# A change to a kernel

A Trainium2 kernel in Tile for eight cores. Each change is traced through the code before it is run; then its result is given, and at the end why.

## The inputs

From the reference program:

~~~python
D_MODEL = 2048
BATCH = 1
SEQ = 256
DEPTH = 1
N_META = 16
POOL_WIDTH = 1024
POOL_GROUPS = 4
POOL_WINDOWS = (2, 4, 8, 16)
POOL_GC = POOL_WIDTH // POOL_GROUPS
CONV_WIDTH = 1024
CONV_K = 3
N_BRANCH = 2
IN_COLS = POOL_WIDTH + 3 * CONV_WIDTH + N_BRANCH * D_MODEL
PEER_HEADS = 8
PEER_QDIM = 256
PEER_HALF = PEER_QDIM // 2
N_KEYS = 128
N_EXPERTS = N_KEYS * N_KEYS
PEER_TOPK = 16
PEER_BLOCK = 128
DN_ALPHA = (2.0 * DEPTH) ** 0.25
DN_BETA = (8.0 * DEPTH) ** -0.25
LN_EPS = 1e-5
kernel_name = "hybrid_pool_shortconv_peer_deepnorm_block"
_drawn_inputs = setup_float32
def setup_float32(seed: int = 0) -> dict:
    key = jax.random.key(0)
    ks = jax.random.split(key, 24)
    f32 = jnp.float32
    L = DEPTH
    def nrm(k, shape, scale):
        return jax.random.normal(k, shape, f32) * scale
    return {
        "x": nrm(ks[0], (BATCH, SEQ, D_MODEL), 1.0),
        "meta_tokens": nrm(ks[1], (N_META, D_MODEL), 1.0),
        "ln_in_g": 1.0 + nrm(ks[2], (D_MODEL,), 0.02),
        "ln_in_b": nrm(ks[3], (D_MODEL,), 0.02),
        "w_in": nrm(ks[4], (L, D_MODEL, IN_COLS), D_MODEL ** -0.5),
        "pool_w": nrm(ks[5], (L, POOL_GROUPS, POOL_GC, POOL_GC), POOL_GC ** -0.5),
        "pool_scale": 1.0 + nrm(ks[6], (L, POOL_WIDTH), 0.02),
        "pool_proj": nrm(ks[7], (L, POOL_WIDTH, D_MODEL), POOL_WIDTH ** -0.5),
        "conv_w": nrm(ks[8], (L, CONV_K, 1, CONV_WIDTH), CONV_K ** -0.5),
        "conv_b": nrm(ks[9], (L, CONV_WIDTH), 0.02),
        "conv_proj": nrm(ks[10], (L, CONV_WIDTH, D_MODEL), CONV_WIDTH ** -0.5),
        "w_out": nrm(ks[11], (L, D_MODEL, D_MODEL), DN_BETA * D_MODEL ** -0.5),
        "ln1_g": 1.0 + nrm(ks[12], (L, D_MODEL), 0.02),
        "ln1_b": nrm(ks[13], (L, D_MODEL), 0.02),
        "peer_wq": nrm(ks[14], (L, D_MODEL, PEER_HEADS * PEER_QDIM), D_MODEL ** -0.5),
        "peer_keys_1": nrm(ks[15], (L, PEER_HEADS, N_KEYS, PEER_HALF), PEER_HALF ** -0.5),
        "peer_keys_2": nrm(ks[16], (L, PEER_HEADS, N_KEYS, PEER_HALF), PEER_HALF ** -0.5),
        "expert_u": nrm(ks[17], (L, N_EXPERTS, D_MODEL), D_MODEL ** -0.5),
        "expert_v": nrm(ks[18], (L, N_EXPERTS, D_MODEL), DN_BETA * PEER_HEADS ** -0.5),
        "ln2_g": 1.0 + nrm(ks[19], (L, D_MODEL), 0.02),
        "ln2_b": nrm(ks[20], (L, D_MODEL), 0.02),
    }
def setup_float32(seed=0):
    import zlib
    import numpy as np
    out = dict(_drawn_inputs(seed))
    spreads = {}
    factors = {'meta_tokens': 3.034,
     'pool_scale': 6.683,
     'conv_b': 6.623,
     'ln2_g': 8.5,
     'ln2_b': 8.361,
     'ln_in_b': 3.259}
    for name, (base, spread) in spreads.items():
        noise = np.random.default_rng([zlib.crc32(name.encode()), seed]).standard_normal(out[name].shape)
        drawn = base * np.exp(spread * noise) if base else spread * noise
        out[name] = __import__('jax').numpy.asarray(drawn.astype(out[name].dtype))
    for name, factor in factors.items():
        out[name] = (out[name] * factor).astype(out[name].dtype)
    return out
def setup_inputs():
    return {k: jnp.asarray(v).astype(jnp.bfloat16) for k, v in setup_float32(0).items()}
~~~

## The kernel

This version passes the check below.

~~~python
import math
from contextlib import ExitStack
import ml_dtypes
import numpy as np
from concourse import bass, mybir
BF = mybir.dt.bfloat16
F32 = mybir.dt.float32
U32 = mybir.dt.uint32
AF = mybir.ActivationFunctionType
ALU = mybir.AluOpType
ALL8 = ("core_a", "core_b", "hbm")
GROUPS = [list(range(8))]
ALPHA = 2.0 ** 0.25
EPS = 1e-5
def input_shard_spec():
    return {
        "pool_proj": (None, None, ALL8),
        "conv_w": (None, None, None, ALL8),
        "conv_b": (None, ALL8),
        "conv_proj": (None, None, ALL8),
        "w_out": (None, None, ALL8),
        "ln1_g": (None, ALL8),
        "ln1_b": (None, ALL8),
        "peer_wq": (None, None, ALL8),
        "peer_keys_1": (None, ALL8, None, None),
        "peer_keys_2": (None, ALL8, None, None),
        "expert_u": (None, ALL8, None),
        "expert_v": (None, ALL8, None),
    }
class InOrder:
    def __init__(self, tc, engine):
        self._tc, self._engine = tc, engine
    def __getattr__(self, name):
        f = getattr(self._engine, name)
        def call(*args, **kwargs):
            ins = f(*args, **kwargs)
            return self._tc.keep_in_program_order(ins)
        return call
class Chained:
    def __init__(self, engine, order):
        self._engine, self._order, self._last = engine, order, None
    def then(self, ins):
        if self._last is not None:
            self._order(ins, self._last, sync=False)
        self._last = ins
        return ins
    def __getattr__(self, name):
        f = getattr(self._engine, name)
        return lambda *args, **kwargs: self.then(f(*args, **kwargs))
def _consts():
    c = np.zeros((128, 1320), np.float32)
    p = np.arange(128)
    m = np.arange(128)
    c[:, 0:128] = np.arange(128)[None, :]
    c[:, 128:144] = np.arange(16)[None, :]
    c[:, 144:152] = p[:, None] // 16 == np.arange(8)[None, :]
    c[:, 152:168] = p[:, None] % 16 == np.arange(16)[None, :]
    c[0:8, 168:296] = np.arange(8)[:, None] == m[None, :] % 8
    for dc in range(8):
        c[:, 296 + 128 * dc:424 + 128 * dc] = (p[:, None] % 16 == m[None, :] // 8) & (m[None, :] % 8 == dc)
    return c.astype(ml_dtypes.bfloat16)
def _pool_coef():
    t = np.zeros((8, 128, 4), np.float32)
    for r in range(8):
        g = r // 2
        t[r, :, g] = 1.0 / (2, 4, 8, 16)[g]
    return t
def kernel(tc, ins, outs):
    nc = tc.nc
    P = 128
    x = ins["x"][0]
    meta = ins["meta_tokens"]
    w_in = ins["w_in"][0].rearrange("(k p) c -> p k c", p=P)
    const_d = nc.inline_tensor(_consts(), name="consts_tab")
    pcoef_d = nc.inline_tensor(_pool_coef(), name="pool_coef_tab")
    with (
        tc.sbuf_pool(name="one", bufs=1) as one,
        tc.sbuf_pool(name="blk", bufs=18) as blkp,
        tc.sbuf_pool(name="ut", bufs=6) as utp,
        tc.sbuf_pool(name="un", bufs=3) as unp,
        tc.sbuf_pool(name="ag", bufs=4) as agp,
        tc.sbuf_pool(name="wk", bufs=2) as wk,
        tc.sbuf_pool(name="rp", bufs=6) as rp,
        tc.psum_pool(name="mm", bufs=4) as mmp,
        tc.psum_pool(name="tp", bufs=2) as tpp,
        tc.psum_pool(name="sm", bufs=2) as smp,
    ):
        V, A, T, S = (InOrder(tc, e) for e in (nc.vector, nc.scalar, nc.tensor, nc.sync))
        def blk(name, shape):
            return blkp.tile(shape, BF, name=name, tag="blk")
        def mm(name, shape, dt=F32):
            return mmp.tile(shape, dt, name=name, tag="mm")
        def tp(name, shape, dt=BF):
            return tpp.tile(shape, dt, name=name, tag="tp")
        def sm(name, shape, dt=F32):
            return smp.tile(shape, dt, name=name, tag="sm")
        def order(inst, dep, sync=True):
            tc.add_manual_dep(
                inst.ins, dep.ins.name,
                mybir.DependencyInfo(mybir.DependencyClass.Sync if sync else mybir.DependencyClass.NoSync,
                                     mybir.DependencyReason.DATA), reason="issue order")
        class Exchanges:
            def __init__(self):
                self.open_ = None
            def group(self, outs, n):
                self.close()
                self.open_ = ExitStack()
                self.cc = self.open_.enter_context(tc.collective(replica_groups=GROUPS, shared_outs=outs, sems=n))
                self.free = list(self.cc.sems)
            def close(self):
                if self.open_ is not None:
                    self.open_.close()
            def send(self, dst, src, acquire=None, **pattern):
                sem = self.free.pop(0)
                inc = self.cc.remote_dma_broadcast_einops(dst, src, remote_sem=sem, **pattern)
                G.then(self.cc.last_trigger)
                self.cc.wait_inc(sem, inc, acquire=[dst if acquire is None else acquire])
            def mark(self):
                n = nc.gpsimd.nop()
                order(n, self.cc.last_trigger, sync=False)
                return n
        ex_ = Exchanges()
        G = Chained(nc.gpsimd, order)
        cb16 = one.tile([P, 1320], BF, name="cb16")
        mt = one.tile([P, 256], BF, name="mt")
        A.dma_start(out=mt[:], in_=meta.rearrange("p (f n) -> (p f) n", f=8))
        xt = [blk(f"x{i}", [P, 2048]) for i in range(2)]
        def load_x(eng, i, h):
            hs = slice(h * 1024, (h + 1) * 1024)
            eng.dma_start(out=xt[i][:, hs], in_=x[i * P:(i + 1) * P, hs])
        load_x(S, 0, 0)
        load_x(A, 0, 1)
        load_x(S, 1, 0)
        load_x(S, 1, 1)
        prow = one.tile([32, P], BF, name="prow")
        nc.gpsimd.dma_start(out=prow[0:16, :], in_=ins["ln_in_g"].rearrange("(k p) -> k p", p=P))
        nc.gpsimd.dma_start(out=prow[16:32, :], in_=ins["ln_in_b"].rearrange("(k p) -> k p", p=P))
        pid = nc.sync.partition_id()
        mhalf = one.tile([P, 1], F32, name="mhalf")
        V.memset(mhalf[:], -0.5)
        act0 = one.tile([P, 1], F32, name="act0")
        A.square(act0[:], mhalf[:])
        heat = one.tile([P, 256], BF, name="heat")
        V.memset(heat[:], 0.0)
        hot0 = mm("hot", [P, 256])
        def warm(n, place=None):
            hot = place("hot", [P, 256]) if place else hot0
            for _ in range(n):
                T.matmul(hot[:], lhsT=heat[:, 0:P], rhs=heat[:], start=True, stop=True)
        epst = one.tile([P, 1], F32, name="epst")
        V.memset(epst[:], EPS / (ALPHA * ALPHA))
        blk8t = one.tile([P, 16, 8], F32, name="blk8t")
        blk8 = blk8t[:].rearrange("p a b -> p (a b)")
        V.memset(blk8t[:], 0.125)
        nc.gpsimd.affine_select(blk8t[:], blk8t[:], pattern=[[-8, 16], [0, 8]], compare_op=ALU.is_ge, fill=0.0,
                                base=0, channel_multiplier=1)
        nc.gpsimd.affine_select(blk8t[:], blk8t[:], pattern=[[8, 16], [0, 8]], compare_op=ALU.is_ge, fill=0.0,
                                base=7, channel_multiplier=-1)
        idt = one.tile([P, P], BF, name="idt")
        ident = idt[:]
        V.memset(ident, 0.0)
        nc.gpsimd.affine_select(ident, ident, pattern=[[-1, P]], compare_op=ALU.not_equal, fill=1.0,
                                base=0, channel_multiplier=1)
        loads = []
        def windowed(inst, w):
            if len(loads) >= w:
                order(inst, loads[-w])
            loads.append(inst)
        def w_cols(name, off, width, parts=1):
            t = blk(name, [P, 16, width])
            n = 16 // parts
            return t, [lambda j=j: S.dma_start(
                out=t[:, j * n:(j + 1) * n, :], in_=w_in[:, j * n:(j + 1) * n, bass.ds(pid * width + off, width)])
                for j in range(parts)]
        w_zc, l_zc = w_cols("w_zc", 3072, 128, 2)
        w_zh, l_zh = w_cols("w_zh", 1024, 128, 2)
        w_zb, l_zb = w_cols("w_zb", 2048, 128)
        w_a, l_a = w_cols("w_a", 0, 128)
        for f in (l_zc[0], l_zh[0], l_zc[1], l_zh[1]):
            f()
        qrow = one.tile([16, P], BF, name="qrow")
        S.dma_start(out=qrow[0:8, :], in_=ins["pool_scale"][0].rearrange("(k p) -> k p", p=P))
        S.dma_start(out=qrow[8:11, :], in_=ins["conv_w"][0].rearrange("k o p -> (k o) p"))
        S.dma_start(out=qrow[11:12, :], in_=ins["conv_b"][:, :])
        for j, nm in enumerate(("ln1_g", "ln1_b")):
            for n in range(2):
                S.dma_start(out=qrow[12 + 2 * j + n:13 + 2 * j + n, :],
                                  in_=ins[nm].rearrange("o (m n) -> o n m", n=2)[:, n])
        l_zb[0]()
        l_a[0]()
        pcoef = one.tile([P, 4], F32, name="pcoef")
        S.dma_start(out=pcoef[:], in_=pcoef_d[bass.ds(pid, 1), :, :].rearrange("a p c -> (a p) c"))
        wg = []
        for j in range(2):
            halves = []
            for kh in range(2):
                t = blk(f"wg{j}{kh}", [P, 8, 256])
                windowed(S.dma_start(
                    out=t[:], in_=w_in[:, kh * 8:(kh + 1) * 8, bass.ds(pid * 256 + 4096 + j * 2048, 256)]), 3)
                halves.append(t)
            wg.append(halves)
        cp = blk("cp", [P, 8, 256])
        windowed(S.dma_start(out=cp[:], in_=ins["conv_proj"][0].rearrange("(k p) n -> p k n", p=P)), 3)
        pw = blk("pw", [P, 8, 256])
        windowed(S.dma_start(out=pw[:], in_=ins["pool_w"][0].rearrange("g (t p) j -> p (g t) j", p=P)), 3)
        pp = blk("pp", [P, 8, 256])
        windowed(S.dma_start(out=pp[:], in_=ins["pool_proj"][0].rearrange("(k p) n -> p k n", p=P)), 3)
        wo = []
        wov = ins["w_out"][0].rearrange("(k p) n -> p k n", p=P)
        for kh in range(2):
            t = blk(f"wo{kh}", [P, 8, 256])
            windowed(S.dma_start(out=t[:], in_=wov[:, kh * 8:(kh + 1) * 8, :]), 3)
            wo.append(t)
        ev = ins["expert_v"][0]
        uv = ins["expert_u"][0].rearrange("(t b j) (a m) -> t a j b m", b=8, j=32, a=4)
        vt = []
        def load_v(i, gate=None):
            t = blk("vt", [P, 2048])
            d = S.dma_start(out=t[:], in_=ev[i * P:(i + 1) * P, :])
            if gate is not None:
                order(d, gate)
            windowed(d, 3)
            vt.append(t)
        uT = []
        stage = {}
        def load_u(t, gate=None):
            un = unp.tile([P, 8, 512], BF, name="un", tag="un")
            for a in range(4):
                d = S.dma_start(out=un[32 * a:32 * a + 32, :, :], in_=uv[t, a])
                if gate is not None:
                    order(d, gate)
                windowed(d, 5)
            stage[t] = un
        def flip_u(i):
            t, h = i // 2, i % 2
            ut = utp.tile([P, 8, 4, 32, 2], BF, name="utt", tag="ut")
            src = stage[t][:, 4 * h:4 * h + 4, :].bitcast(F32).rearrange("p b (i k) -> p k b i", k=8)
            V.transpose(ut[:].rearrange("p k b j q -> p k b (j q)").bitcast(F32), src)
            uT.append(ut)
        def u_lhs(i, c):
            if i < 2:
                return uT[i][:, c, :]
            return uT[i][:, c // 2, :, :, c % 2].rearrange("p b j -> p (b j)")
        g2r = one.tile([8, 2, 256], BF, name="g2r")
        for j, nm in enumerate(("ln2_g", "ln2_b")):
            S.dma_start(out=g2r[:, j, :], in_=ins[nm][0].rearrange("(d n) -> d n", d=8))
        iota = cb16[:, 0:128]
        io16b = cb16[:, 128:144]
        band = cb16[:, 144:152]
        eye16 = cb16[:, 152:168]
        sel4 = cb16[0:8, 168:296]
        sel = cb16[:, 296:1320].rearrange("p (d m) -> p d m", d=8)
        mv = one.tile([P, 3, 2], F32, name="mv")
        e2 = one.tile([P, 3], F32, name="e2")
        sums = one.tile([P, 2, 2, 2], F32, name="sums")
        rs = one.tile([P, 3], F32, name="rs")
        nmean = one.tile([P, 3], F32, name="nmean")
        junk = rp.tile([P, 1024], BF, name="junk", tag="r")
        junkv = rp.tile([P, 1024], BF, name="junkv", tag="r")
        def row_sums(i, h):
            src = xt[i][:, h * 1024:(h + 1) * 1024]
            V.tensor_scalar(junkv[:], src, 1.0, 0.0, op0=ALU.mult, op1=ALU.add,
                                    accum_out=sums[:, i, h, 0:1])
            A.activation(junk[:], src, AF.Square, accum_out=sums[:, i, h, 1:2])
        def bn(t, nq, w, col):
            st = wk.tile([P, nq, 6], F32, name=f"st{col}", bufs=1)
            for q in range(nq):
                V.bn_stats(st[:, q, :], t[:, q * w:(q + 1) * w])
            V.bn_aggr(mv[:, col, :], st[:].rearrange("p a b -> p (a b)"))
        def e2_of(col):
            V.scalar_tensor_tensor(e2[:, col:col + 1], mv[:, col, 0:1], mv[:, col, 0:1], mv[:, col, 1:2],
                                           op0=ALU.mult, op1=ALU.add)
        def apply_ln(t, col, eng):
            eng.tensor_scalar(t, t, nmean[:, col:col + 1], rs[:, col:col + 1], op0=ALU.add, op1=ALU.mult)
        def stats(i):
            a, b = sums[:, i, 0, :], sums[:, i, 1, :]
            V.tensor_scalar(nmean[:, i:i + 1], a[:, 0:1], b[:, 0:1], -1.0 / 2048, op0=ALU.add, op1=ALU.mult)
            V.tensor_scalar(e2[:, i:i + 1], a[:, 1:2], b[:, 1:2], 1.0 / 2048, op0=ALU.add, op1=ALU.mult)
            V.scalar_tensor_tensor(e2[:, i:i + 1], nmean[:, i:i + 1], nmean[:, i:i + 1], e2[:, i:i + 1],
                                   op0=ALU.mult, op1=ALU.subtract)
            V.tensor_scalar(e2[:, i:i + 1], e2[:, i:i + 1], -1.0, 0.0, op0=ALU.mult, op1=ALU.max)
            V.tensor_scalar(e2[:, i:i + 1], e2[:, i:i + 1], EPS, None, op0=ALU.add)
            G.tensor_tensor(rs[:, i:i + 1], e2[:, i:i + 1], mhalf[:], op=ALU.pow)
        pcol = one.tile([P, 32], F32, name="pcol")
        g_in, b_in = pcol[:, 0:16], pcol[:, 16:32]
        row_sums(0, 0)
        bn(mt, 1, 256, 2)
        V.scalar_tensor_tensor(mv[:, 2, 1:2], mv[:, 2, 0:1], mv[:, 2, 0:1], mv[:, 2, 1:2],
                               op0=ALU.mult, op1=ALU.add)
        warm(18)
        ms_ps = sm("ms_ps", [P, 2])
        T.matmul(ms_ps[:], lhsT=blk8, rhs=mv[:, 2, :], start=True, stop=True)
        row_sums(0, 1)
        row_sums(1, 0)
        V.tensor_copy(mv[:, 2, :], ms_ps[:])
        G.tensor_scalar_mul(nmean[:, 2:3], mv[:, 2, 0:1], -1.0)
        G.tensor_tensor(e2[:, 2:3], nmean[:, 2:3], nmean[:, 2:3], op=ALU.mult)
        G.tensor_tensor(e2[:, 2:3], mv[:, 2, 1:2], e2[:, 2:3], op=ALU.subtract)
        G.tensor_scalar(e2[:, 2:3], e2[:, 2:3], 0.0, EPS, op0=ALU.max, op1=ALU.add)
        stats(0)
        row_sums(1, 1)
        nmr = one.tile([P, 1], F32, name="nmr")
        G.tensor_tensor(nmr[:], nmean[:, 0:1], rs[:, 0:1], op=ALU.mult)
        G.tensor_tensor(rs[:, 2:3], e2[:, 2:3], mhalf[:], op=ALU.pow)
        apply_ln(mt[:], 2, G)
        A.activation(xt[0][:, 1024:2048], xt[0][:, 1024:2048], AF.Identity, bias=nmr[:], scale=rs[:, 0:1])
        apply_ln(xt[0][:, 0:1024], 0, V)
        warm(29)
        pcol_ps = sm("pcol_ps", [P, 32], BF)
        T.transpose(pcol_ps[:], prow[0:32, :], ident[0:32, 0:32])
        stats(1)
        V.tensor_copy(pcol[:], pcol_ps[:])
        apply_ln(xt[1][:, 0:1024], 1, V)
        apply_ln(xt[1][:, 1024:2048], 1, V)
        hT = agp.tile([P, 16, 272], BF, name="hT", tag="ag")
        br = agp.tile([P, 8, 2, 256], BF, name="br", tag="ag")
        ma = agp.tile([P, 2, 8, 2, P], BF, name="ma", tag="ag")
        ha = agp.tile([P, 2, 16, P], BF, name="ha", tag="ag")
        st_r = one.tile([P, 2, 8, 6], F32, name="st_r")
        ex_.group([br[:], ma[:], ha[:], st_r[:]], 8)
        zc_ps = mm("zc_ps", [P, 272])
        zh_ps = mm("zh_ps", [P, 272])
        def proj_k(ps, w, k, lo):
            T.matmul(ps[:, lo:272], lhsT=w[:, k, :], rhs=hT[:, k, lo:272], start=(k == 0), stop=(k == 15))
        turned = []
        def turn_x(i, k4):
            if i == 0:
                turned.append((tp if k4 < 2 else mm)("hT_ps", [P, 4, 256], BF))
            for j in range(4):
                k = k4 * 4 + j
                T.transpose(turned[k4][:, j, i * P:(i + 1) * P], xt[i][:, k * P:(k + 1) * P], ident)
        mT_ps = sm("mT_ps", [P, 2, P], BF)
        turn_x(0, 0)
        turn_x(0, 1)
        warm(6)
        turn_x(0, 2)
        turn_x(0, 3)
        for h in range(2):
            T.transpose(mT_ps[:, h, :], mt[:, h * P:(h + 1) * P], ident)
        for h in range(2):
            v = hT[:, h:16:2, 0:16]
            V.tensor_tensor(v, mT_ps[:, h, :].rearrange("p (r f) -> p f r", f=8),
                                    g_in[:, h:16:2].unsqueeze(2).to_broadcast([P, 8, 16]), op=ALU.mult)
            G.tensor_tensor(v, v, b_in[:, h:16:2].unsqueeze(2).to_broadcast([P, 8, 16]), op=ALU.add)
        for k4 in range(4):
            turn_x(1, k4)
        for k4 in (0, 1, 3, 2):
            for j in range(4):
                k = k4 * 4 + j
                src = turned[k4][:, j, :]
                if k4 in (1, 2):
                    V.tensor_scalar(hT[:, k, 16:272], src, g_in[:, k:k + 1], b_in[:, k:k + 1],
                                    op0=ALU.mult, op1=ALU.add)
                else:
                    A.activation(hT[:, k, 16:272], src, AF.Identity, bias=b_in[:, k:k + 1], scale=g_in[:, k:k + 1])
        for k in range(16):
            proj_k(zc_ps, w_zc, k, 14)
            proj_k(zh_ps, w_zh, k, 14)
        h_own = one.tile([P, 2, 256], BF, name="h_own")
        S.dma_start(out=h_own[:], in_=hT[:, bass.ds(pid * 2, 2), 16:272])
        un0 = []
        def load_nat(i, gate=None):
            t = blk("un0", [P, 2048])
            d = S.dma_start(out=t[:], in_=ins["expert_u"][0][i * P:(i + 1) * P, :])
            if gate is not None:
                order(d, gate)
            windowed(d, 3)
            un0.append(t)
        def proj(name, w, lo):
            ps = mm(name, [P, 272])
            for k in range(16):
                T.matmul(ps[:, lo:272], lhsT=w[:, k, :], rhs=hT[:, k, lo:272],
                                 start=(k == 0), stop=(k == 15))
            return ps
        zc = rp.tile([P, 272], F32, name="zc", tag="r")
        A.copy(zc[:, 14:272], zc_ps[:, 14:272])
        zb_ps = proj("zb_ps", w_zb, 16)
        qcol_ps = sm("qcol_ps", [P, 16], BF)
        T.transpose(qcol_ps[:], qrow[:], ident[0:16, 0:16])
        qcol = one.tile([P, 16], F32, name="qcol")
        V.tensor_copy(qcol[:], qcol_ps[:])
        pscale, cw, cb = qcol[:, 0:8], qcol[:, 8:11], qcol[:, 11:12]
        g1, b1 = qcol[:, 12:14], qcol[:, 14:16]
        z = rp.tile([P, 272], F32, name="z", tag="r")
        V.tensor_mul(z[:, 14:272], zh_ps[:, 14:272], zc[:, 14:272])
        cv = rp.tile([P, 256], F32, name="cv", tag="r")
        V.tensor_scalar(cv[:], z[:, 14:270], cw[:, 0:1], cb[:], op0=ALU.mult, op1=ALU.add)
        V.scalar_tensor_tensor(cv[:], z[:, 15:271], cw[:, 1:2], cv[:], op0=ALU.mult, op1=ALU.add)
        V.scalar_tensor_tensor(cv[:], z[:, 16:272], cw[:, 2:3], cv[:], op0=ALU.mult, op1=ALU.add)
        pay = one.tile([P, 2, 256], BF, name="pay")
        V.tensor_mul(pay[:, 0, :], zb_ps[:, 16:272], cv[:])
        a_ps = proj("a_ps", w_a, 0)
        av = rp.tile([P, 272], F32, name="av", tag="r")
        A.copy(av[:], a_ps[:])
        s2 = rp.tile([P, 272], F32, name="s2", tag="r")
        s4 = rp.tile([P, 272], F32, name="s4", tag="r")
        acc = rp.tile([P, 256], F32, name="acc", tag="r")
        V.tensor_add(s2[:, 1:272], av[:, 1:272], av[:, 0:271])
        V.scalar_tensor_tensor(acc[:], s2[:, 16:272], pcoef[:, 0:1], av[:, 16:272],
                                       op0=ALU.mult, op1=ALU.subtract)
        V.tensor_add(s4[:, 3:272], s2[:, 3:272], s2[:, 1:270])
        V.scalar_tensor_tensor(acc[:], s4[:, 16:272], pcoef[:, 1:2], acc[:], op0=ALU.mult, op1=ALU.add)
        V.tensor_add(s2[:, 7:272], s4[:, 7:272], s4[:, 3:268])
        V.scalar_tensor_tensor(acc[:], s2[:, 16:272], pcoef[:, 2:3], acc[:], op0=ALU.mult, op1=ALU.add)
        V.tensor_add(s4[:, 15:272], s2[:, 15:272], s2[:, 7:264])
        V.scalar_tensor_tensor(pay[:, 1, :], s4[:, 16:272], pcoef[:, 3:4], acc[:],
                                       op0=ALU.mult, op1=ALU.add)
        for n in range(2):
            ex_.send(br[:, :, n, :], pay[:, n, :], repeat="R p f -> S p R f")
        gates = blkp.tile([P, 2, 2, 256], F32, name="gates", tag="blk")
        for j in range(2):
            for m in range(2):
                ps = mm("g_ps", [P, 256])
                for k in range(16):
                    T.matmul(ps[:], lhsT=wg[j][k // 8][:, k % 8, m * P:(m + 1) * P],
                                     rhs=hT[:, k, 16:272], start=(k == 0), stop=(k == 15))
                A.activation(gates[:, j, m, :], ps[:], AF.Sigmoid)
        A.activation(act0[:], gates[:, 1, 1, 0:1], AF.Sqrt, bias=epst[:], scale=0.0)
        wq = []
        wqv = ins["peer_wq"][0].rearrange("(p c) n -> p c n", c=16)
        def load_wq(kh, gate=None):
            t = blk(f"wq{kh}", [P, 8, 256])
            d = S.dma_start(out=t[:], in_=wqv[:, kh * 8:(kh + 1) * 8, :])
            if gate is not None:
                order(d, gate)
            windowed(d, 3)
            wq.append(t)
        mT = one.tile([P, 2, 2, P], BF, name="mT")
        yp = blkp.tile([P, 2, 8, P], BF, name="yp", tag="blk")
        t1 = {}
        def conv_part(tt):
            ts = slice(tt * P, (tt + 1) * P)
            for m in range(2):
                pb = mm("yb_ps", [P, P])
                for r in range(8):
                    T.matmul(pb[:], lhsT=cp[:, r, m * P:(m + 1) * P], rhs=br[:, r, 0, ts],
                             start=(r == 0), stop=(r == 7))
                t1[tt, m] = rp.tile([P, P], F32, name="t1", tag="r")
                V.scalar_tensor_tensor(t1[tt, m][:], pb[:], 1.0 / ALPHA, gates[:, 1, m, ts],
                                       op0=ALU.mult, op1=ALU.mult)
        def pool_mix(tt, place):
            ts = slice(tt * P, (tt + 1) * P)
            for h in range(2):
                ps = place("yp_ps", [P, 4, P], F32)
                for q in range(4):
                    g, jt = 2 * h + q // 2, q % 2
                    for ct in range(2):
                        T.matmul(ps[:, q, :], lhsT=pw[:, g * 2 + ct, jt * P:(jt + 1) * P], rhs=br[:, g * 2 + ct, 1, ts],
                                 start=(ct == 0), stop=(ct == 1))
                if h:
                    V.tensor_tensor(yp[:, tt, 4:8, :], ps[:], pscale[:, 4:8].unsqueeze(2).to_broadcast([P, 4, P]),
                                    op=ALU.mult)
                else:
                    for q in range(4):
                        A.mul(yp[:, tt, q, :], ps[:, q, :], pscale[:, q:q + 1])
        def pool_part(tt):
            ts = slice(tt * P, (tt + 1) * P)
            for m in range(2):
                pa = mm("ya_ps", [P, P])
                for r in range(8):
                    T.matmul(pa[:], lhsT=pp[:, r, m * P:(m + 1) * P], rhs=yp[:, tt, r, :], start=(r == 0), stop=(r == 7))
                t2 = wk.tile([P, P], F32, name="t2")
                V.scalar_tensor_tensor(t2[:], pa[:], 1.0 / ALPHA, gates[:, 0, m, ts], op0=ALU.mult, op1=ALU.mult)
                V.tensor_add(mT[:, tt, m, :], t1[tt, m][:], t2[:])
            ex_.send(ma[:, tt].rearrange("p r m t -> p r (m t)"), mT[:, tt].rearrange("p m t -> p (m t)"),
                     acquire=ma[:, tt], repeat="R p f -> S p R f")
            return ex_.mark()
        conv_part(0)
        pool_mix(0, tp)
        conv_part(1)
        pool_mix(1, sm)
        kn = one.tile([P, 2, P], BF, name="kn")
        d = pool_part(0)
        for j in range(2):
            order(S.dma_start(out=kn[:, j, :], in_=ins[f"peer_keys_{j + 1}"][0, 0]), d)
        sent2 = pool_part(1)
        load_wq(0, sent2)
        h1 = one.tile([P, 2, 2, P], BF, name="h1")
        st_s = one.tile([P, 2, 6], F32, name="st_s")
        zps = []
        def out_proj(tt):
            ts = slice(tt * P, (tt + 1) * P)
            ps = mm("wo_ps", [P, 256])
            for k in range(16):
                T.matmul(ps[:], lhsT=ma[:, tt, k // 2, k % 2, :], rhs=wo[k // 8][:, k % 8, :],
                                 start=(k == 0), stop=False)
            for n in range(2):
                T.matmul(ps[:, n * P:(n + 1) * P], lhsT=h_own[:, n, ts], rhs=ident,
                                 start=False, stop=(n == 1))
            zps.append(ps)
        def send_stats(tt):
            V.bn_stats(st_s[:, tt], zps[tt][:])
            ex_.send(st_r[:, tt], st_s[:, tt], repeat="R p f -> S p R f")
            return ex_.mark()
        ms = one.tile([P, 2, 2], F32, name="ms")
        rs1 = one.tile([P, 2], F32, name="rs1")
        def std1(tt):
            V.bn_aggr(ms[:, tt], st_r[:, tt].rearrange("p r q -> p (r q)"))
            A.activation(rs1[:, tt:tt + 1], ms[:, tt, 1:2], AF.Sqrt, bias=epst[:])
        def normed(tt, between=None):
            V.reciprocal(rs1[:, tt:tt + 1], rs1[:, tt:tt + 1])
            xh = wk.tile([P, 256], BF, name="xh")
            V.tensor_scalar(xh[:], zps[tt][:], ms[:, tt, 0:1], rs1[:, tt:tt + 1], op0=ALU.subtract, op1=ALU.mult)
            if between:
                between()
            hps = sm("h1_ps", [P, 2, P], BF)
            for n in range(2):
                T.transpose(hps[:, n, :], xh[:, n:256:2], ident)
            for n in range(2):
                V.tensor_scalar(h1[:, tt, n, :], hps[:, n, :], g1[:, n:n + 1], b1[:, n:n + 1],
                                op0=ALU.mult, op1=ALU.add)
        def send_h(tt):
            ex_.send(ha[:, tt].rearrange("p (c n) t -> p c (n t)", n=2), h1[:, tt].rearrange("p n t -> p (n t)"),
                     acquire=ha[:, tt], repeat="R (p c) f -> S (R p) c f", sizes={"c": 8})
            return ex_.mark()
        def turn_u(i, h, eng=None):
            if h == 0:
                uT.append(utp.tile([P, 16, P], BF, name="utt", tag="ut"))
            ps = tp("uT_ps", [P, 8, P])
            for c in range(8):
                T.transpose(ps[:, c, :], un0[i][:, h * 8 + c:2048:16], ident)
            return lambda: (V.tensor_copy if eng else A.copy)(uT[i][:, h * 8:(h + 1) * 8, :], ps[:])
        warm(14, mm)
        out_proj(0)
        load_wq(1, send_stats(0))
        out_proj(1)
        kT = one.tile([P, 2, P], BF, name="kT")
        kps = sm("kps", [P, 2, P], BF)
        for j in range(2):
            T.transpose(kps[:, j, :], kn[:, j, :], ident)
        std1(0)
        A.copy(kT[:], kps[:])
        warm(6, mm)
        normed(0, lambda: send_stats(1))
        load_nat(0, send_h(0))
        std1(1)
        warm(10, mm)
        normed(1)
        sent3 = send_h(1)
        load_nat(1, sent3)
        d = S.dma_start(out=cb16[:, 0:296], in_=const_d[:, 0:296])
        order(d, sent3)
        rk = one.tile([P, 3, 32], BF, name="rk")
        gr = agp.tile([P, 2, 8, 16, 16], BF, name="gr", tag="ag")
        ex_.group([rk[:], gr[:]], 3)
        load_u(1)
        load_u(2)
        load_u(3)
        qT = one.tile([P, 2, 2, P], BF, name="qT")
        sc = rp.tile([P, 4, P], F32, name="sc", tag="r")
        def q_mm(tt, j):
            ps = mm("q_ps", [P, P])
            for k in range(16):
                T.matmul(ps[:], lhsT=wq[k // 8][:, k % 8, j * P:(j + 1) * P], rhs=ha[:, tt, k, :],
                                 start=(k == 0), stop=(k == 15))
            A.copy(qT[:, tt, j, :], ps[:])
        def scores(tt):
            s_ps = sm("s_ps", [P, 2, P])
            for j in range(2):
                T.matmul(s_ps[:, j, :], lhsT=qT[:, tt, j, :], rhs=kT[:, j, :], start=True, stop=True)
            A.copy(sc[:, tt * 2:tt * 2 + 2, :], s_ps[:])
        act = agp.tile([P, 16, 256], BF, name="act", tag="ag")
        def u_tile(i, between=None):
            ps = mm("u_ps", [P, 256])
            for c in range(16):
                if c == 4 and between:
                    between()
                T.matmul(ps[:].rearrange("p (a t) -> p a t", a=2), lhsT=u_lhs(i, c), rhs=ha[:, :, c, :],
                                 start=(c == 0), stop=(c == 15))
            A.activation(act[:, i, :], ps[:], AF.Gelu)
        v16 = one.tile([P, 4, 16], F32, name="v16")
        i16 = one.tile([P, 4, 16], U32, name="i16")
        i16f = one.tile([P, 4, 16], BF, name="i16f")
        tv = one.tile([P, 2, 16], F32, name="tv")
        ti = one.tile([P, 2, 16], U32, name="ti")
        R = one.tile([P, 3, 2, 16], BF, name="R")
        def top16(v, ix, src, scr):
            return [lambda: V.max(v[:, 0:8], src),
                    lambda: V.max_index(ix[:, 0:8], v[:, 0:8], src),
                    lambda: V.match_replace(scr, v[:, 0:8], src, -3.0e38),
                    lambda: V.max(v[:, 8:16], scr),
                    lambda: V.max_index(ix[:, 8:16], v[:, 8:16], scr)]
        def weave(*lists):
            for ops in zip(*lists):
                for f in ops:
                    f()
        def rows(tt):
            weave(*(top16(v16[:, j, :], i16[:, j, :], sc[:, j, :], wk.tile([P, P], F32, name="s2m")[:])
                    for j in (2 * tt, 2 * tt + 1)))
            A.copy(i16f[:, 2 * tt:2 * tt + 2, :], i16[:, 2 * tt:2 * tt + 2, :])
        negm = [wk.tile([P, 1], F32, name="negm") for _ in range(2)]
        ex = [wk.tile([P, 16], F32, name="ex") for _ in range(2)]
        zsum = [wk.tile([P, 1], F32, name="zsum") for _ in range(2)]
        def pairs(tt):
            cand = wk.tile([P, 16, 16], F32, name="cand")
            c2 = wk.tile([P, 256], F32, name="c2")
            add = [lambda: V.tensor_tensor(
                cand[:], v16[:, tt * 2, :].unsqueeze(2).to_broadcast([P, 16, 16]),
                v16[:, tt * 2 + 1, :].unsqueeze(1).to_broadcast([P, 16, 16]), op=ALU.add)]
            neg = [lambda: V.tensor_scalar_mul(negm[tt][:], tv[:, tt, 0:1], -1.0)]
            return add + top16(tv[:, tt, :], ti[:, tt, :], cand[:].rearrange("p a b -> p (a b)"), c2[:]) + neg
        def expo(tt):
            A.activation(ex[tt][:], tv[:, tt, :], AF.Exp, bias=negm[tt][:], scale=1.0, accum_out=zsum[tt][:])
        def gate(tt):
            rz = wk.tile([P, 1], F32, name="rz")
            V.reciprocal(rz[:], zsum[tt][:])
            V.tensor_scalar(R[:, 2, tt, :], ex[tt][:], rz[:], 1.0 / ALPHA, op0=ALU.mult, op1=ALU.mult)
        ab = one.tile([P, 2, 2, 16], U32, name="ab")
        abf = one.tile([P, 2, 2, 16], BF, name="abf")
        iota8 = one.tile([P, P, 8], BF, name="iota8")
        G.tensor_copy(iota8[:], iota.unsqueeze(2).to_broadcast([P, P, 8]))
        def split_index():
            V.tensor_scalar(ab[:, 0], ti[:], 4, None, op0=ALU.logical_shift_right)
            V.tensor_scalar(ab[:, 1], ti[:], 15, None, op0=ALU.bitwise_and)
            V.tensor_copy(abf[:], ab[:])
        def lookup(tt, j):
            eq = wk.tile([P, 16, 16], BF, name="eq", bufs=4)
            def total():
                with nc.allow_low_precision("small integers are exact in bf16"):
                    V.reduce_sum(R[:, j, tt, :], eq[:], axis=mybir.AxisListType.X)
            return [lambda: V.tensor_tensor(eq[:], abf[:, j, tt, :].unsqueeze(2).to_broadcast([P, 16, 16]),
                                            io16b.unsqueeze(1).to_broadcast([P, 16, 16]), op=ALU.is_equal),
                    lambda: V.tensor_tensor(eq[:], eq[:], i16f[:, tt * 2 + j, :].unsqueeze(1).to_broadcast([P, 16, 16]),
                                            op=ALU.mult),
                    total]
        q_mm(0, 0)
        q_mm(0, 1)
        done = turn_u(0, 0)
        scores(0)
        done()
        turn_u(0, 1)()
        q_mm(1, 0)
        q_mm(1, 1)
        rows(0)
        u_tile(0, lambda: scores(1))
        turn_u(1, 0)()
        turn_u(1, 1)()
        rows(1)
        u_tile(1)
        flip_u(2)
        flip_u(3)
        load_u(4)
        u_tile(2)
        g2 = one.tile([P, 2, 256], BF, name="g2")
        for j in range(2):
            gb_ps = sm("gb_ps", [P, 256])
            T.matmul(gb_ps[:], lhsT=sel4, rhs=g2r[:, j, :], start=True, stop=True)
            A.copy(g2[:, j, :], gb_ps[:])
        u_tile(3)
        flip_u(4)
        flip_u(5)
        load_u(5)
        load_v(0)
        load_v(1)
        weave(pairs(0), pairs(1))
        u_tile(4)
        flip_u(6)
        flip_u(7)
        load_u(6)
        load_v(2)
        u_tile(5)
        expo(0)
        expo(1)
        flip_u(8)
        flip_u(9)
        load_v(3)
        u_tile(6)
        u_tile(7)
        gate(0)
        gate(1)
        split_index()
        flip_u(10)
        weave(lookup(0, 0), lookup(0, 1), lookup(1, 0), lookup(1, 1))
        u_tile(8)
        u_tile(9)
        rt_ps = sm("rt_ps", [16, 3, 2, P], BF)
        for c in range(3):
            for tt in range(2):
                T.transpose(rt_ps[:, c, tt, :], R[:, c, tt, :], ident)
        rt = one.tile([16, 3, 8, 2, 16], BF, name="rt")
        for c in range(3):
            A.copy(rt[:, c], rt_ps[:, c].rearrange("p h (s t) -> p s h t", s=8))
        ex_.send(rk[:], rt[:].rearrange("p c s h t -> p c (s h t)"),
                 rearrange="R k c (S t) -> S (R k) c t", sizes={"S": 8, "R": 8})
        load_u(7, ex_.mark())
        S.dma_start(out=cb16[:, 296:1320], in_=const_d[:, 296:1320])
        for i in range(4, 6):
            load_v(i)
        u_tile(10)
        flip_u(11)
        flip_u(12)
        flip_u(13)
        gs = agp.tile([P, 2, 8, 16, 16], BF, name="gs", tag="ag")
        def g_hot(g):
            tk = slice(g * 8, (g + 1) * 8)
            oa = wk.tile([P, P, 8], BF, name="oa")
            ob = wk.tile([P, P, 8], BF, name="ob")
            def row(c):
                return rk[:, c, tk].unsqueeze(1).to_broadcast([P, P, 8])
            V.tensor_tensor(ob[:], iota8[:], row(1), op=ALU.is_equal)
            V.tensor_tensor(ob[:], ob[:], row(2), op=ALU.mult)
            V.tensor_tensor(oa[:], iota8[:], row(0), op=ALU.is_equal)
            return oa, ob
        def g_mm(g, hot):
            oa, ob = hot
            for h in range(2):
                ps = sm("G_ps", [P, 4, P])
                for j in range(4):
                    T.matmul(ps[:, j, :], lhsT=ob[:, :, h * 4 + j], rhs=oa[:, :, h * 4 + j],
                                     start=True, stop=True)
                t0 = (g % 2) * 8 + h * 4
                A.copy(gs[:, g // 2, :, :, t0:t0 + 4], ps[:].rearrange("p t (s i) -> p s i t", s=8))
        coef = act
        def send_g(h):
            ex_.send(gr[:, h].rearrange("p r i t -> p r (i t)"), gs[:, h].rearrange("p r i t -> p r (i t)"),
                     acquire=gr[:, h], rearrange="R p S f -> S p R f")
        def mul_g(h, i):
            c = coef[:, i, h * P:(h + 1) * P].rearrange("p (r t) -> p r t", r=8)
            V.tensor_tensor(c, c, gr[:, h, :, i, :], op=ALU.mult)
        h0 = g_hot(0)
        u_tile(11)
        g_mm(0, h0)
        h1_ = g_hot(1)
        flip_u(14)
        u_tile(12)
        g_mm(1, h1_)
        send_g(0)
        load_v(6, ex_.mark())
        for i in range(7, 16):
            load_v(i)
        flip_u(15)
        u_tile(13)
        h2_ = g_hot(2)
        u_tile(14)
        for i in range(13):
            mul_g(0, i)
        g_mm(2, h2_)
        h3_ = g_hot(3)
        u_tile(15)
        for i in range(13, 16):
            mul_g(0, i)
        A.activation(act0[:], epst[:], AF.Sqrt, bias=epst[:], scale=0.0)
        def v_mm(ps, i, dc, ts):
            T.matmul(ps[:], lhsT=coef[:, i, ts], rhs=vt[i][:, dc * 512:(dc + 1) * 512],
                             start=(i == 0), stop=(i == 15))
        def evac(ys, dc, ps):
            cs = dc * 512
            V.tensor_copy(ys[:, cs:cs + 256], ps[:, 0:256])
            A.copy(ys[:, cs + 256:cs + 512], ps[:, 256:512])
        def scatter(ys, rc, pieces):
            for cs in pieces:
                ex_.send(rc[:, cs], ys[:, cs], rearrange="R (S p) f -> S (R p) f", sizes={"S": 8, "R": 8})
        mine = one.tile([P, 2, 16, 16], BF, name="mine")
        def spread(tt):
            hz = agp.tile([P, 16, 16, 8], BF, name="hz", tag="ag")
            V.tensor_tensor(hz[:], mine[:, tt].unsqueeze(3).to_broadcast([P, 16, 16, 8]),
                            band.unsqueeze(1).unsqueeze(1).to_broadcast([P, 16, 16, 8]), op=ALU.mult)
            return hz
        def hidden_rows(fin, hz):
            for c in range(16):
                T.matmul(fin[:, c:256:16], lhsT=hz[:, c].rearrange("p a b -> p (a b)"), rhs=eye16,
                         start=False, stop=False)
        def add_rows(fin, rc, chunks):
            for dc in chunks:
                T.matmul(fin[:], lhsT=sel[:, dc, :], rhs=rc[:, dc * 256:(dc + 1) * 256],
                         start=(dc == 0), stop=(dc == 7))
        def row_stats(fin):
            st = wk.tile([P, 6], F32, name="stf")
            V.bn_stats(st[:], fin[:])
            m2 = wk.tile([P, 2], F32, name="m2")
            V.bn_aggr(m2[:], st[:])
            V.scalar_tensor_tensor(m2[:, 1:2], m2[:, 0:1], m2[:, 0:1], m2[:, 1:2], op0=ALU.mult, op1=ALU.add)
            return m2
        def finish(tt, fin, m2, parts):
            tp2 = tp("tp2", [P, 2], F32)
            T.matmul(tp2[:], lhsT=blk8, rhs=m2[:], start=True, stop=True)
            mr = wk.tile([P, 2], F32, name="mr")
            V.tensor_scalar(mr[:, 0:1], tp2[:, 0:1], -1.0, None, op0=ALU.mult)
            V.scalar_tensor_tensor(mr[:, 1:2], mr[:, 0:1], mr[:, 0:1], tp2[:, 1:2], op0=ALU.mult, op1=ALU.subtract)
            V.tensor_scalar(mr[:, 1:2], mr[:, 1:2], -1.0, 0.0, op0=ALU.mult, op1=ALU.max)
            A.activation(mr[:, 1:2], mr[:, 1:2], AF.Sqrt, bias=epst[:])
            t = rp.tile([P, 256], F32, name="t", tag="r")
            yo = rp.tile([P, 256], BF, name="yo", tag="r")
            V.scalar_tensor_tensor(t[:], fin[:], mr[:, 0:1], g2[:, 0], op0=ALU.add, op1=ALU.mult)
            V.reciprocal(mr[:, 1:2], mr[:, 1:2])
            V.scalar_tensor_tensor(yo[:], t[:], mr[:, 1:2], g2[:, 1], op0=ALU.mult, op1=ALU.add)
            of = ofs[:, tt]
            w = P // parts
            rows_ = [slice(j * w, (j + 1) * w) for j in range(parts)]
            for ps_ in rows_:
                ex_.send(of[ps_], yo[ps_], repeat="R p f -> S p R f")
            ov = outs[0][0].rearrange("(a r p) (d n) -> a p d r n", a=2, r=8, d=8)[tt]
            for j, ps_ in enumerate(rows_):
                (A if j else S).dma_start(out=ov[j * w // 8:(j + 1) * w // 8].rearrange("p d r n -> (p d) r n"),
                                          in_=of[ps_])
        ts0, ts1 = slice(0, P), slice(P, 2 * P)
        ps0 = [mm("y_ps", [P, 512]) for _ in range(4)]
        ys, rcs = (unp.tile([P, 2, 2048], BF, name=n, tag="un") for n in ("ys", "rcs"))
        ofs = unp.tile([P, 2, 8, 256], BF, name="ofs", tag="un")
        for i in range(16):
            for dc in range(4):
                v_mm(ps0[dc], i, dc, ts0)
            if i == 3:
                g_mm(3, h3_)
                send_g(1)
        S.dma_start(out=mine[:], in_=ha[:, :, :, bass.ds(pid * 16, 16)])
        for i in range(16):
            mul_g(1, i)
        ys0, ys1 = ys[:, 0], ys[:, 1]
        ex_.group([rcs[:], ofs[:]], 8)
        for dc in range(4):
            evac(ys0, dc, ps0[dc])
        rc0, rc1 = rcs[:, 0], rcs[:, 1]
        scatter(ys0, rc0, [slice(0, 2048)])
        hz0 = spread(0)
        for dc in range(5):
            cs = slice(dc * 512, dc * 512 + 512) if dc < 3 else slice(768 + dc * 256, 1024 + dc * 256)
            ps = mm("y_ps", [P, cs.stop - cs.start])
            for i in range(16):
                T.matmul(ps[:], lhsT=coef[:, i, ts1], rhs=vt[i][:, cs], start=(i == 0), stop=(i == 15))
            V.tensor_copy(ys1[:, cs], ps[:])
            if dc == 0:
                fin0 = sm("fin", [P, 256])
                add_rows(fin0, rc0, range(4))
                hidden_rows(fin0, hz0)
                add_rows(fin0, rc0, range(4, 8))
                m20 = row_stats(fin0)
                hz1 = spread(1)
            if dc == 1:
                finish(0, fin0, m20, 1)
                scatter(ys1, rc1, [slice(0, 1024)])
        scatter(ys1, rc1, [slice(1024, 1536), slice(1536, 1792), slice(1792, 2048)])
        fin1 = sm("fin", [P, 256])
        add_rows(fin1, rc1, range(4))
        hidden_rows(fin1, hz1)
        add_rows(fin1, rc1, range(4, 8))
        finish(1, fin1, row_stats(fin1), 2)
        ex_.close()
~~~

## The check

Each version is built for the chip and then run in the instruction-level simulator with its race detector on. The run must end, and the outputs must be finite and agree with the reference within bounds. A version can fail by a data race, a semaphore race, a deadlock, NaN or inf, wrong values, a read of memory that it has not written, or a refusal by the build. The simulator fills memory that was never written with NaN and refuses most reads of bytes that still belong to an earlier tile. Tile gives a tile its slot at its first write; tiles of one tag take their slots in the order in which the code first writes them, while other ready work may be reordered; a deadlock over slots is found when the kernel is built.

## Change 1, to the kernel above

~~~diff
--- before.py
+++ after.py
@@ -212,7 +212,9 @@
             windowed(S.dma_start(out=t[:], in_=wov[:, kh * 8:(kh + 1) * 8, :]), 3)
             wo.append(t)
         ev = ins["expert_v"][0]
-        uv = ins["expert_u"][0].rearrange("(t b j) (a m) -> t a j b m", b=8, j=32, a=4)
+        eu = ins["expert_u"][0]
+        uv = eu[128:1920].rearrange("(t b j) (a m) -> t a j b m", b=8, j=32, a=4)
+        ul = eu[1920:2048].rearrange("(b j) (a m) -> a j b m", j=32, a=4)
         vt = []
         def load_v(i, gate=None):
             t = blk("vt", [P, 2048])
@@ -225,20 +227,21 @@
         stage = {}
         def load_u(t, gate=None):
             un = unp.tile([P, 8, 512], BF, name="un", tag="un")
+            nb = 8 if t < 7 else 4
             for a in range(4):
-                d = S.dma_start(out=un[32 * a:32 * a + 32, :, :], in_=uv[t, a])
+                d = S.dma_start(out=un[32 * a:32 * a + 32, 0:nb, :], in_=uv[t, a] if t < 7 else ul[a])
                 if gate is not None:
                     order(d, gate)
                 windowed(d, 5)
             stage[t] = un
         def flip_u(i):
-            t, h = i // 2, i % 2
+            t, h = (i - 1) // 2, (i - 1) % 2
             ut = utp.tile([P, 8, 4, 32, 2], BF, name="utt", tag="ut")
             src = stage[t][:, 4 * h:4 * h + 4, :].bitcast(F32).rearrange("p b (i k) -> p k b i", k=8)
             V.transpose(ut[:].rearrange("p k b j q -> p k b (j q)").bitcast(F32), src)
             uT.append(ut)
         def u_lhs(i, c):
-            if i < 2:
+            if i < 1:
                 return uT[i][:, c, :]
             return uT[i][:, c // 2, :, :, c % 2].rearrange("p b j -> p (b j)")
         g2r = one.tile([8, 2, 256], BF, name="g2r")
@@ -537,15 +540,13 @@
         warm(10, mm)
         normed(1)
         sent3 = send_h(1)
-        load_nat(1, sent3)
-        d = S.dma_start(out=cb16[:, 0:296], in_=const_d[:, 0:296])
-        order(d, sent3)
+        load_u(0, sent3)
+        S.dma_start(out=cb16[:, 0:296], in_=const_d[:, 0:296])
         rk = one.tile([P, 3, 32], BF, name="rk")
         gr = agp.tile([P, 2, 8, 16, 16], BF, name="gr", tag="ag")
         ex_.group([rk[:], gr[:]], 3)
         load_u(1)
         load_u(2)
-        load_u(3)
         qT = one.tile([P, 2, 2, P], BF, name="qT")
         sc = rp.tile([P, 4, P], F32, name="sc", tag="r")
         def q_mm(tt, j):
@@ -613,14 +614,14 @@
             V.tensor_scalar(ab[:, 0], ti[:], 4, None, op0=ALU.logical_shift_right)
             V.tensor_scalar(ab[:, 1], ti[:], 15, None, op0=ALU.bitwise_and)
             V.tensor_copy(abf[:], ab[:])
-        def lookup(tt, j):
+        def lookup(tt, j, eng=V):
             eq = wk.tile([P, 16, 16], BF, name="eq", bufs=4)
             def total():
                 with nc.allow_low_precision("small integers are exact in bf16"):
-                    V.reduce_sum(R[:, j, tt, :], eq[:], axis=mybir.AxisListType.X)
-            return [lambda: V.tensor_tensor(eq[:], abf[:, j, tt, :].unsqueeze(2).to_broadcast([P, 16, 16]),
+                    eng.tensor_reduce(R[:, j, tt, :], eq[:], axis=mybir.AxisListType.X, op=ALU.add)
+            return [lambda: eng.tensor_tensor(eq[:], abf[:, j, tt, :].unsqueeze(2).to_broadcast([P, 16, 16]),
                                             io16b.unsqueeze(1).to_broadcast([P, 16, 16]), op=ALU.is_equal),
-                    lambda: V.tensor_tensor(eq[:], eq[:], i16f[:, tt * 2 + j, :].unsqueeze(1).to_broadcast([P, 16, 16]),
+                    lambda: eng.tensor_tensor(eq[:], eq[:], i16f[:, tt * 2 + j, :].unsqueeze(1).to_broadcast([P, 16, 16]),
                                             op=ALU.mult),
                     total]
         q_mm(0, 0)
@@ -633,46 +634,51 @@
         q_mm(1, 1)
         rows(0)
         u_tile(0, lambda: scores(1))
-        turn_u(1, 0)()
-        turn_u(1, 1)()
+        flip_u(1)
+        flip_u(2)
+        load_u(3)
         rows(1)
         u_tile(1)
-        flip_u(2)
         flip_u(3)
-        load_u(4)
         u_tile(2)
         g2 = one.tile([P, 2, 256], BF, name="g2")
         for j in range(2):
             gb_ps = sm("gb_ps", [P, 256])
             T.matmul(gb_ps[:], lhsT=sel4, rhs=g2r[:, j, :], start=True, stop=True)
             A.copy(g2[:, j, :], gb_ps[:])
-        u_tile(3)
         flip_u(4)
+        load_u(4)
         flip_u(5)
+        flip_u(6)
         load_u(5)
         load_v(0)
+        u_tile(3)
+        u_tile(4)
+        weave(pairs(0), pairs(1))
+        u_tile(5)
+        flip_u(7)
+        flip_u(8)
+        load_u(6)
         load_v(1)
-        weave(pairs(0), pairs(1))
-        u_tile(4)
-        flip_u(6)
-        flip_u(7)
-        load_u(6)
         load_v(2)
-        u_tile(5)
+        u_tile(6)
         expo(0)
         expo(1)
-        flip_u(8)
+        u_tile(7)
         flip_u(9)
-        load_v(3)
-        u_tile(6)
-        u_tile(7)
+        flip_u(10)
+        u_tile(8)
         gate(0)
         gate(1)
         split_index()
-        flip_u(10)
-        weave(lookup(0, 0), lookup(0, 1), lookup(1, 0), lookup(1, 1))
-        u_tile(8)
+        flip_u(11)
+        pooled_lookup = lookup(1, 1, G)
+        for f in pooled_lookup:
+            f()
+        weave(lookup(0, 0), lookup(0, 1), lookup(1, 0))
         u_tile(9)
+        u_tile(10)
+        u_tile(11)
         rt_ps = sm("rt_ps", [16, 3, 2, P], BF)
         for c in range(3):
             for tt in range(2):
@@ -684,12 +690,12 @@
                  rearrange="R k c (S t) -> S (R k) c t", sizes={"S": 8, "R": 8})
         load_u(7, ex_.mark())
         S.dma_start(out=cb16[:, 296:1320], in_=const_d[:, 296:1320])
-        for i in range(4, 6):
+        for i in range(3, 6):
             load_v(i)
-        u_tile(10)
-        flip_u(11)
         flip_u(12)
         flip_u(13)
+        flip_u(14)
+        u_tile(12)
         gs = agp.tile([P, 2, 8, 16, 16], BF, name="gs", tag="ag")
         def g_hot(g):
             tk = slice(g * 8, (g + 1) * 8)
@@ -718,28 +724,23 @@
             c = coef[:, i, h * P:(h + 1) * P].rearrange("p (r t) -> p r t", r=8)
             V.tensor_tensor(c, c, gr[:, h, :, i, :], op=ALU.mult)
         h0 = g_hot(0)
-        u_tile(11)
+        u_tile(13)
         g_mm(0, h0)
         h1_ = g_hot(1)
-        flip_u(14)
-        u_tile(12)
+        flip_u(15)
+        u_tile(14)
         g_mm(1, h1_)
         send_g(0)
         load_v(6, ex_.mark())
         for i in range(7, 16):
             load_v(i)
-        flip_u(15)
-        u_tile(13)
         h2_ = g_hot(2)
-        u_tile(14)
-        for i in range(13):
-            mul_g(0, i)
+        u_tile(15)
         g_mm(2, h2_)
-        h3_ = g_hot(3)
-        u_tile(15)
-        for i in range(13, 16):
+        for i in range(16):
             mul_g(0, i)
         A.activation(act0[:], epst[:], AF.Sqrt, bias=epst[:], scale=0.0)
+        h3_ = g_hot(3)
         def v_mm(ps, i, dc, ts):
             T.matmul(ps[:], lhsT=coef[:, i, ts], rhs=vt[i][:, dc * 512:(dc + 1) * 512],
                              start=(i == 0), stop=(i == 15))
@@ -774,11 +775,11 @@
         def finish(tt, fin, m2, parts):
             tp2 = tp("tp2", [P, 2], F32)
             T.matmul(tp2[:], lhsT=blk8, rhs=m2[:], start=True, stop=True)
-            mr = wk.tile([P, 2], F32, name="mr")
+            mr = wk.tile([P, 3], F32, name="mr")
             V.tensor_scalar(mr[:, 0:1], tp2[:, 0:1], -1.0, None, op0=ALU.mult)
-            V.scalar_tensor_tensor(mr[:, 1:2], mr[:, 0:1], mr[:, 0:1], tp2[:, 1:2], op0=ALU.mult, op1=ALU.subtract)
-            V.tensor_scalar(mr[:, 1:2], mr[:, 1:2], -1.0, 0.0, op0=ALU.mult, op1=ALU.max)
-            A.activation(mr[:, 1:2], mr[:, 1:2], AF.Sqrt, bias=epst[:])
+            V.tensor_scalar(mr[:, 2:3], tp2[:, 1:2], EPS / (ALPHA * ALPHA), None, op0=ALU.add)
+            V.scalar_tensor_tensor(mr[:, 1:2], mr[:, 0:1], mr[:, 0:1], tp2[:, 1:2], op0=ALU.mult, op1=ALU.min)
+            A.activation(mr[:, 1:2], mr[:, 1:2], AF.Sqrt, bias=mr[:, 2:3], scale=-1.0)
             t = rp.tile([P, 256], F32, name="t", tag="r")
             yo = rp.tile([P, 256], BF, name="yo", tag="r")
             V.scalar_tensor_tensor(t[:], fin[:], mr[:, 0:1], g2[:, 0], op0=ALU.add, op1=ALU.mult)
@@ -815,7 +816,7 @@
         hz0 = spread(0)
         for dc in range(5):
             cs = slice(dc * 512, dc * 512 + 512) if dc < 3 else slice(768 + dc * 256, 1024 + dc * 256)
-            ps = mm("y_ps", [P, cs.stop - cs.start])
+            ps = (mm if dc else tp)("y_ps", [P, cs.stop - cs.start], F32)
             for i in range(16):
                 T.matmul(ps[:], lhsT=coef[:, i, ts1], rhs=vt[i][:, cs], start=(i == 0), stop=(i == 15))
             V.tensor_copy(ys1[:, cs], ps[:])
~~~

### Trace

1. Hunks in diff order.
 - `uv`/`ul`: DRAM views of `expert_u`, rows 128..1919 and 1920..2047.
 - `load_u`: block count `nb`, 4 for t=7. `flip_u`, `u_lhs`: indices shift by one.
 - After `send_h(1)`: `load_nat(1)` gives way to `load_u(0, sent3)`; the `cb16[:, 0:296]` load loses its explicit edge; `load_u(3)` moves later.
 - `lookup`: gains an engine argument and uses `tensor_reduce`; one of four lookups goes to `G`.
 - Schedule: `flip_u`, `load_u`, `load_v`, `u_tile` reordered (tags `un`, `ut`, `blk`).
 - `g_hot(3)`, `mul_g(0, i)` and `g_mm(2)` move.
 - `finish`: `mr` is [P,3], with new variance arithmetic.
 - `y_ps` for dc=0 moves from tag `mm` to `tp`.

2. Do the row ranges tile correctly? The shard has 16384/8 = 2048 rows. `eu[128:1920]` has 1792 = 7·8·32 rows, so t runs 0..6. `ul` has 128 = 4·32 rows. `flip_u(1)` has t=0, h=0: rows 128..255. `flip_u(8)` has t=3, h=1: 128+3·256+128 = 1024 = 8·128. `flip_u(14)` has t=6, h=1: 128+1536+128 = 1792 = 14·128. `flip_u(15)` has t=7, h=0: 1920. Every tile i holds rows from 128·i.

3. Does `flip_u(15)` read unwritten blocks of the half-filled stage? It takes `stage[t][:, 4*h:4*h+4, :]` with h=0, blocks 0..3. `load_u(7)` writes `0:nb` with nb=4, in four partition groups a=0..3 covering 0..127. Blocks 4..7 have no reader. DMA shapes agree: [32,4,512] against `ul[a]` as j,b,m = 32,4,512.

4. `uT` is indexed by append order. `turn_u(0, 0)` appends entry 0, and the flips then appear as 1,2,3,4,5,6,7,8,9,10,11,12,13,14,15. `u_lhs` uses the natural layout only for i=0. Entry 1 is now a [P,8,4,32,2] tile read as `uT[i][:, c // 2, :, :, c % 2]`. The turned tile takes columns `h * 8 + c:2048:16`, column 16p+c on partition p; the flips keep the layout that tiles 2 onwards already had, so the contraction against `ha` matches.

5. Slots of `un`, three. Stages 0,1,2 fill them. `load_u(3)` needs stage 0 free: flips 1 and 2 stand just above it. `load_u(4)` needs stage 1: flips 3 and 4 precede. `load_u(5)` needs flips 5 and 6, `load_u(6)` needs 7 and 8, and `load_u(7)` needs 9 and 10; all precede. `ys`, `rcs` and `ofs` then need stages 5, 6, 7, that is flips 11..15, all written earlier. No load waits on a flip that follows it.

6. Slots of `ut`, six. Entry i needs `u_tile(i-6)`. `flip_u(6)` needs `u_tile(0)`; `u_tile(0..2)` precede. `flip_u(8)` needs `u_tile(2)`, and `u_tile(5)` has been written. `flip_u(11)` needs `u_tile(5)`; `u_tile(8)` has been written. `flip_u(14)` needs `u_tile(8)`; `u_tile(11)` precedes. `flip_u(15)` needs `u_tile(9)`. Each `u_tile(i)` also follows `flip_u(i)`: tile 11 follows flip 11, tile 12 follows flip 14, tile 15 follows flip 15. Vector and tensor orders form no cycle.

7. Could the sync queue hang? `load_u(0, sent3)` waits for the mark after `send_h(1)`, which needs none of the later loads. `load_u(7, ex_.mark())` waits for the `rk` send, needing `rt`, the lookups, `flip_u(11)` and `u_tile(11)`; those need `load_u(5)`, issued earlier. The `windowed` edges point only backwards.

8. The removed edge `order(d, sent3)`: does a `cb16` reader depend on it? `cb16` is its own tile in pool `one`, and its readers take Tile's own edges from the load. It protected no reused bytes, so only timing changes.

9. `blk`, 18 slots: one `un0` tile fewer. In first-write order there are 15 early tiles, `gates`, `yp`, `wq0`, `wq1`, one `un0`, then 16 `vt`. The 16 live `vt` need slots of tiles whose last readers (projections, `q_mm`, `turn_u(0, 1)`) come earlier than the loads that need them. `load_v` indices run 0, 1, 2, 3..5, 6, 7..15, so `vt` stays in order.

10. The pooled lookup. `lookup(1, 1, G)` reads `abf`, `io16b`, `i16f` and writes `eq` and `R[:, 1, 1, :]`, all SBUF, so the engine's lack of PSUM access is not touched. `eq` has `bufs=4` and four tiles. Could the bare NoSync chain leave the G read-after-write unordered? Tile adds data edges itself, and all three steps stay on the same partitions, so no Q7 core reads another core's share. `rt_ps` transposes read `R` through tracked edges.

11. Is the reduction legal on G? It is along the free axis X, output bf16 within `allow_low_precision`, the sum having one nonzero term below 128, exact. The Trainium skill page on the GPSIMD engine recommends VectorE for free-axis reductions as a matter of choice and records `tensor_reduce` running on GPSIMD along partitions; it does not say the free form is refused. The builder's own check is not printed. This is the residual doubt. The Vector side merely spells `reduce_sum` as an add reduction.

12. `oa`/`ob`, two slots each. `g_hot(2)` needs `g_mm(0)`, `g_hot(3)` needs `g_mm(1)`; both precede. `g_hot(3)` now follows `mul_g(0, 0..15)` and precedes `g_mm(3, h3_)` inside the i==3 trip. `mul_g(0, i)` needs `gr` half 0 from `send_g(0)` and `act` up to tile 15; `u_tile(15)` is written above. `g_mm(2)` writes `gs[:, 1]`, not the half being sent. `v_mm` at i=0 waits for `mul_g`, which does not depend on it.

13. `finish`: with m the mean and E the second moment, `mr[:, 2:3]` = E+ε and `mr[:, 1:2]` = min(m², E). Sqrt(−min+E+ε) = sqrt(max(E−m², 0)+ε), equal to the former expression. The min instruction has one PSUM tensor, `tp2[:, 1:2]`; `mr[:, 0:1]` is SBUF. The bias is an fp32 [P,1] operand written just above. `mr` grows by 4 bytes.

14. `y_ps` under `tp`: 512·4 = 2048 B, one bank; pools total 4+2+2 = 8 banks. Earlier `uT_ps` tiles were drained by `done()` and the second `turn_u`. `tp2` of `finish(0)` takes the other slot, and that of `finish(1)` comes after the copy of dc=0. Single-bank tiles, each group with its own `start`. The `mm` tiles for dc=1..4 follow the four `evac` calls.

15. Semaphores: the middle group still sends 3 (`rk`, two `gr`), and the last 1+1+1+3+2 = 8. Unchanged.

16. No fault was found with certainty or on a possible schedule. The riskiest new access is `flip_u(15)` on the half-written stage, closed by `4 * h:4 * h + 4` with h=0; the G reduction carries the remaining build doubt. The forecast is a pass.

Verdict before the run: it passes the check (chance of passing: 83 in 100).

### Result

The version was refused by the build.

~~~text
AssertionError: tensor_tensor on nc.gpsimd: is_equal with in0 dt.bfloat16, in1 dt.bfloat16 and out dt.bfloat16 has no Pool-engine datapath: with a floating-point out the Pool engine runs only pow, or add, subtract and mult on floating-point inputs (neuron-cc: NCC_IBIR766 "the Pool engine only supports pow/add/subtract/mult for float TensorTensor", or NCC_IXCG966 / NCC_IXCG083 when in0 is a 32- or 64-bit integer); use nc.vector.tensor_tensor
~~~

## Trying a fix

The build refuses a `tensor_tensor` with `is_equal` on `nc.gpsimd` with bf16 inputs and a bf16 output: in a `tensor_tensor` with a floating-point output the Pool engine runs only pow, or add, subtract and mult on floating-point inputs. `pooled_lookup = lookup(1, 1, G)` sets it off, since the first lambda of `lookup` became `eng.tensor_tensor(... op=ALU.is_equal)` on `abf`, `io16b` and `eq`, all BF tiles. Step 10 checked memory and Step 11 only the reduction; neither checked this operation. The comparison has to come from the Vector engine, as the message asks. The next lambda is a bf16 `mult`, which the message permits, so it and the reduction can stay on `G` and part of the lookup stays offloaded. The other printed `G.tensor_tensor` calls use mult, subtract, add or pow, and `g_hot` compares on `V`; no second place needs mending.

~~~diff
--- before.py
+++ after.py
@@ -620,5 +620,5 @@
                 with nc.allow_low_precision("small integers are exact in bf16"):
                     eng.tensor_reduce(R[:, j, tt, :], eq[:], axis=mybir.AxisListType.X, op=ALU.add)
-            return [lambda: eng.tensor_tensor(eq[:], abf[:, j, tt, :].unsqueeze(2).to_broadcast([P, 16, 16]),
+            return [lambda: V.tensor_tensor(eq[:], abf[:, j, tt, :].unsqueeze(2).to_broadcast([P, 16, 16]),
                                             io16b.unsqueeze(1).to_broadcast([P, 16, 16]), op=ALU.is_equal),
                     lambda: eng.tensor_tensor(eq[:], eq[:], i16f[:, tt * 2 + j, :].unsqueeze(1).to_broadcast([P, 16, 16]),
~~~

The only pooled comparison moves to `V`; `eq` is then written by Vector and read by Pool, an edge that Tile tracks. No tile, slot or semaphore count changes: `eq` keeps four tiles over four slots, and `V` writes this one before the other lookups, so no cycle arises. The remaining risk is the free-axis `tensor_reduce` on `G`, which the build had not yet reached and may refuse in turn. The rest of the change traces clean. Chance of passing: 62 in 100.

The patched version was refused by the build.

~~~text
AssertionError: assertion failed: (engine == EngineType::DVE &&
matches!(axis, AxisListType::X | AxisListType::XY | AxisListType::XYZ |
AxisListType::XYZW)) ||
(engine == EngineType::Pool &&
matches!(axis, AxisListType::C | AxisListType::XYZWC))
~~~

### A second try, on top of the first

The first try's cause was right but its patch fell short: the `is_equal` refusal is gone, and the doubt Step 11 left open now shows. The assertion allows axes X, XY, XYZ and XYZW only on DVE, and on Pool only C and XYZWC. In `lookup(1, 1, G)`, `total` still calls `eng.tensor_reduce` with `AxisListType.X`, so the engine and axis satisfy neither arm. Axis C would sum over partitions, another result, so this `tensor_reduce` along X must run on `V`; the kernel's passing `V.reduce_sum` supplies it. Only the `mult` can stay on `G`. Calling `total` inside the `pooled_lookup` loop would put it ahead of the other lookups in Vector order and make them wait for Pool, so it follows the `weave`, before `rt_ps` reads `R`.

~~~diff
--- before.py
+++ after.py
@@ -619,5 +619,5 @@
             def total():
                 with nc.allow_low_precision("small integers are exact in bf16"):
-                    eng.tensor_reduce(R[:, j, tt, :], eq[:], axis=mybir.AxisListType.X, op=ALU.add)
+                    V.reduce_sum(R[:, j, tt, :], eq[:], axis=mybir.AxisListType.X)
             return [lambda: V.tensor_tensor(eq[:], abf[:, j, tt, :].unsqueeze(2).to_broadcast([P, 16, 16]),
                                             io16b.unsqueeze(1).to_broadcast([P, 16, 16]), op=ALU.is_equal),
@@ -674,7 +674,8 @@
         flip_u(11)
         pooled_lookup = lookup(1, 1, G)
-        for f in pooled_lookup:
+        for f in pooled_lookup[:2]:
             f()
         weave(lookup(0, 0), lookup(0, 1), lookup(1, 0))
+        pooled_lookup[2]()
         u_tile(9)
         u_tile(10)
~~~

The reduction returns to the form that passed before the change, and Pool keeps one bf16 `mult`, which the first message lists as supported. The four `eq` tiles still fill four slots, so delaying the last sum blocks no other lookup. Tile tracks the Vector, Pool, Vector chain through `eq`, and `R` is complete before the transposes. What remains is a fault later in the reordered schedule, which no build has reached yet. Chance of passing: 83 in 100.

The patched version passed the check.

The run confirms that both refusals are gone, with one `mult` left on `G`; the patched version was not run on a chip. The patch cures the fault and gives up the pooled comparison and reduction. The first try's "it and the reduction can stay on `G`" was false: the next build refused the reduction along X there. Placing `pooled_lookup[2]()` after the `weave` was not tested alone, so its need is not proven.

## Why change 1 failed

An engine argument can change the legality of any call made through it. The build's two messages give the rules: elementwise operators are limited on Pool for a floating-point output, and a `tensor_reduce` along the free axis belongs to the Vector engine. Before the change every `lookup` instruction was issued through `V`, which kept all four lookups inside both rules.

On a chip. The build refuses this version, so no program exists and nothing reaches a chip.

The trace in hindsight. Step 10 went wrong by an omission, and Step 11 left a deciding question open. Step 10 took `lookup(1, 1, G)` and checked memory space, slots and ordering, but never the operator of each instruction. `op=ALU.is_equal` on the Pool engine was assumed legal without a word.

The printed code hinted at it: every `G.tensor_tensor` of the passing kernel uses `ALU.mult`, `ALU.add`, `ALU.subtract` or `ALU.pow`, while `ALU.is_equal` in a `tensor_tensor` appears only on `V`. That is a hint, not the rule; the first message supplies the rule.

Step 11 asked the right question about the reduction and left it open. The second build answered it with a refusal. The Trainium skill's GPSIMD Engine Reference sends free-axis reductions to VectorE, which Step 11 read as a matter of choice only.

Step 16 carried both on: it called `flip_u(15)` the riskiest new access and forecast a pass, although the comparison was unchecked and the reduction unsettled. Step 10's statement about the cores is sound, since all operands start at partition 0.

To carry over. When instructions move from the Vector engine to the Pool engine, check them one at a time: for an elementwise one, its operator together with its input and output dtypes; for a reduction, its axis. A doubt about what the build accepts on that engine should lower the forecast, even where memory, slots and ordering all hold.
